# A change to a kernel

A Trainium2 kernel in Tile for eight cores. Each change is traced through the code before it is run; then its result is given, and at the end why.

## The inputs

From the reference program:

~~~python
D_MODEL = 2048
BATCH = 1
SEQ = 1024
DEPTH = 1
N_META = 16
D_ATTN = D_MODEL // 2
D_LRU = D_MODEL // 2
N_HEADS = 8
HEAD_DIM = D_ATTN // (2 * N_HEADS)
V_DIM = 2 * HEAD_DIM
N_LRU_BLOCKS = 8
LRU_BLOCK = D_LRU // N_LRU_BLOCKS
CONV_WIDTH = 4
LRU_C = 8.0
N_BUCKETS = 32
MAX_DISTANCE = 128
Q_BLOCK = 128
NORM_EPS = 1e-6
SUBLN_EPS = 1e-5
D_IN = 4 * D_ATTN + 2 * D_LRU
NEG_INF = -1e30
kernel_name = "hymba_diffattn_rglru_block"
_first_inputs = setup_float32
_narrow_inputs = setup_float32
~~~

The reference program's inputs, by name, type and shape, before any split over the cores:

~~~text
x: bfloat16 [1, 1024, 2048]
meta_tokens: bfloat16 [16, 2048]
rel_bias: bfloat16 [32, 8]
norm_g: bfloat16 [1, 2048]
w_in: bfloat16 [1, 2048, 6144]
conv_w: bfloat16 [1, 4, 1024]
conv_b: bfloat16 [1, 1024]
w_a: bfloat16 [1, 8, 128, 128]
b_a: bfloat16 [1, 1024]
w_x: bfloat16 [1, 8, 128, 128]
b_x: bfloat16 [1, 1024]
lru_lambda: bfloat16 [1, 1024]
lam_q1: bfloat16 [1, 64]
lam_k1: bfloat16 [1, 64]
lam_q2: bfloat16 [1, 64]
lam_k2: bfloat16 [1, 64]
subln_g: bfloat16 [1, 128]
w_out: bfloat16 [1, 2048, 2048]
final_g: bfloat16 [2048]
~~~

## The kernel

This version passes the check below. Lines that stand in the diff are not repeated here, as marked.

~~~python
import math
import numpy as np
from concourse import mybir
import concourse.bass as bass
from concourse.masks import make_identity
BF = mybir.dt.bfloat16
F32 = mybir.dt.float32
ACT = mybir.ActivationFunctionType
ALU = mybir.AluOpType
AX = mybir.AxisListType
G = [list(range(8))]
W8 = ("core_a", "core_b", "hbm")
D = 2048
KT = 16
NM = 16
# ... lines 16 to 21 stand in the diff
        "b_a": (None, W8),
        "b_x": (None, W8),
        "lru_lambda": (None, W8),
        "w_a": (None, W8, None, None),
        "w_x": (None, W8, None, None),
        "w_out": (None, None, W8),
        "final_g": (W8,),
    }
def buckets():
    d = np.arange(128)
    big = 16 + (np.log(np.maximum(d, 1).astype(np.float32) / np.float32(16)) / np.float32(math.log(8.0)) * np.float32(16)).astype(np.int32)
    return np.where(d < 16, d, np.minimum(big, 31))
def kernel(tc, ins, outs):
    nc = tc.nc
    out = outs[0]
    x = ins["x"][0]
    from contextlib import ExitStack
    es = ExitStack()
    with es:
        cst = es.enter_context(tc.sbuf_pool(name="cst", bufs=1))
# ... lines 42 to 51 stand in the diff
            clock[0] += max(0.07, rhs.shape[-1] * 0.000514)
            nc.tensor.matmul(out, lhsT=lhsT, rhs=rhs, start=start, stop=stop)
# ... lines 54 to 62 stand in the diff
        make_identity(nc, ident[:])
        identf = cst.tile([128, 128], F32, name="identf")
        make_identity(nc, identf[:])
        anti = cst.tile([128, 128], BF, name="anti")
        nc.gpsimd.memset(anti[:], 0.0)
        nc.gpsimd.affine_select(out=anti[:], in_=anti[:], compare_op=ALU.not_equal, fill=1.0, base=-127,
                                pattern=[[1, 128]], channel_multiplier=1)
        ones = cst.tile([128, 128], F32, name="ones")
# ... lines 71 to 114 stand in the diff
        rtab = cst.tile([1, 367], BF, name="rtab")
        nc.gpsimd.memset(rtab[:], 0.0)
        nc.gpsimd.memset(rtab[:, 240:367], -1e30)
        bk = buckets()
        for bi in range(31):
            ds_ = np.nonzero(bk == bi)[0]
            lo, hi = 239 - int(ds_[-1]), 240 - int(ds_[0])
            nc.gpsimd.tensor_copy(rtab[:, lo:hi], rb[:, bi:bi + 1].to_broadcast([1, hi - lo]))
        bwin = cst.tile([128, 240], BF, name="bwin")
        rsrc = rtab[:]
        nc.gpsimd.dma_start(out=bwin[:], in_=bass.AP(rsrc.tensor, rsrc.offset, [[rsrc.ap[0][0], 1], [1, 128], [1, 240]]))
        prg = ps.tile([128, 16], BF, name="bk")
        tr(prg[:], pr[0:16, :], ident[0:16, 0:16])
        gcol = cst.tile([128, KT], F32, name="gcol")
        nc.vector.tensor_copy(gcol[:], prg[:])
        def fold_g(s, ns=1, eng=None):
# ... lines 131 to 171 stand in the diff
        Vm = cst.tile([NM, 128], BF, name="Vm")
# ... lines 173 to 195 stand in the diff
            vgs.add(j)
# ... lines 197 to 204 stand in the diff
            a0, b0 = CH[ci]
            yield 0.5
            while any(e[2] == ('l', ci - 1) for e in secs):
                yield 0.5
# ... lines 209 to 216 stand in the diff
            nc.vector.scalar_tensor_tensor(cv, uT[:, s0 + 2:s0 + 2 + n], cw[2], cv, ALU.mult, ALU.add)
# ... lines 218 to 233 stand in the diff
            yield 1.0
            while ci not in gls:
                yield 0.5
# ... lines 237 to 245 stand in the diff
            nc.scalar.activation(a2, a2, ACT.Sqrt)
            nc.vector.scalar_tensor_tensor(tg, tg, 1.0, gl, ALU.add, ALU.mult)
            yield 2.0
# ... lines 249 to 261 stand in the diff
        stage = {}
        def after(j, n):
            while stage.get(j, 9) < n:
                yield 0.3
        def attention(j):
# ... lines 267 to 272 stand in the diff
            for m in range(2):
                S.append(ps.tile([128, 1024], F32, name="s", bufs=2))
                X.append(ps.tile([128, NM], F32, name="bk") if split else None)
            segs = [([S[0][:, c:min(c + 512, N)], S[1][:, c:min(c + 512, N)]], c, min(512, N - c)) for c in range(0, min(N, 1024), 512)]
            if split:
                segs.append(([X[0][:], X[1][:]], 1024, NM))
            wc = max(0, 128 * j - 96)
            win = [(wc, N - wc, 240 - (N - wc))]
            for dst, c, w in segs:
                for m in range(2):
                    pr_ = slice(64 * m, 64 * m + 64)
                    hit = any(max(c, wc) < min(c + w, wc + ww) for wc, ww, _ in win)
                    mm(dst[m], lhsT=qT[pr_, j * 128:(j + 1) * 128], rhs=kT[pr_, c:c + w], start=True, stop=not hit)
            for wc, ww, b0 in win:
                for dst, c, w in segs:
                    lo, hi = max(c, wc), min(c + w, wc + ww)
                    if lo >= hi:
                        continue
                    for m in range(2):
                        mm(dst[m][:, lo - c:hi - c], lhsT=anti[:], rhs=bwin[:, b0 + lo - wc:b0 + hi - wc],
                                         start=False, stop=True)
# ... lines 294 to 300 stand in the diff
                nm = st[:, m:m + 1]
                nc.vector.reduce_max(nm, S[m][:, 0:M], axis=AX.X, negate=True)
                if split:
                    nc.vector.reduce_max(st[:, 4 + m:5 + m], X[m][:], axis=AX.X, negate=True)
                    nc.vector.tensor_tensor(nm, nm, st[:, 4 + m:5 + m], ALU.min)
                if m == 0:
                    yield 0.2 + 1.1 * f
            for m in range(2):
                nm = st[:, m:m + 1]
                e = E[m]
                nc.scalar.activation(e[:, 0:M], S[m][:, 0:M], ACT.Exp, bias=nm, accum_out=st[:, 2 + m:3 + m])
                if split:
                    nc.scalar.activation(e[:, M:N], X[m][:], ACT.Exp, bias=nm, accum_out=st[:, 6 + m:7 + m])
            stage[j] = 1
            yield 0.9 + 2.2 * f
            if split:
                for m in range(2):
                    nc.vector.tensor_tensor(st[:, 2 + m:3 + m], st[:, 2 + m:3 + m], st[:, 6 + m:7 + m], ALU.add)
            l1, l2 = st[:, 2:3], st[:, 3:4]
            nc.vector.reciprocal(st[:, 8:9], l2)
            nc.vector.scalar_tensor_tensor(st[:, 9:10], l1, nlam[:], st[:, 8:9], ALU.mult, ALU.mult)
            P = E[0]
            nc.vector.tensor_scalar(E[1][:, 0:N], E[1][:, 0:N], st[:, 9:10], None, ALU.mult)
            nc.vector.tensor_tensor(P[:, 0:N], E[1][:, 0:N], E[0][:, 0:N], ALU.add)
            nc.vector.scalar_tensor_tensor(st[:, 10:11], l1, 1e-5, l1, ALU.mult, ALU.mult)
            yield 0.9 + 1.0 * f
            yield from after(j - 2, 3)
            PT = wk.tile([128, NT, 128], BF, name="PT")
            PTm = wk.tile([NM, 128], BF, name="PTm")
            b = 0
            while b <= j:
                nb = min(4, j + 1 - b)
                tp = ps.tile([128, 4, 128], BF, name="bk")
                for i in range(nb):
                    tr(tp[:, i, :], P[:, NM + (b + i) * 128:NM + (b + i + 1) * 128], ident[:])
                if b == 0:
                    nc.scalar.copy(PT[:, b:b + nb, :], tp[:, 0:nb, :])
                else:
                    nc.vector.tensor_copy(PT[:, b:b + nb, :], tp[:, 0:nb, :])
                b += nb
            tp = ps.tile([NM, 128], BF, name="bk")
            tr(tp[:], P[:, 0:NM], ident[:])
            nc.vector.tensor_copy(PTm[:], tp[:])
            stage[j] = 2
            yield 1.0
            while j not in vgs:
                yield 0.3
            O = ps.tile([128, 128], F32, name="bk")
            for b in range(j + 1):
                mm(O[:], lhsT=PT[:, b, :], rhs=VG2[:, b, 0, :], start=b == 0, stop=False)
            mm(O[:], lhsT=PTm[:], rhs=Vm[:], start=False, stop=True)
            stage[j] = 3
            yield 0.3
            sq = wk.tile([128, 128], BF, name="sq")
            nc.scalar.activation(sq[:], O[:], ACT.Square, accum_out=st[:, 11:12])
            yield 0.6
            nc.vector.scalar_tensor_tensor(st[:, 12:13], st[:, 11:12], 1.0 / 128, st[:, 10:11], ALU.mult, ALU.add)
            nc.gpsimd.tensor_tensor(st[:, 13:14], st[:, 12:13], mhalf[:], ALU.pow)
# ... lines 359 to 364 stand in the diff
            at = wk.tile([128, 128], BF, name="at")
            nc.vector.tensor_scalar(at[:], tp[:], gsub[:], None, ALU.mult)
# ... lines 367 to 377 stand in the diff
            ci = [i for i, (a, b) in enumerate(CH) if a <= j < b][0]
            o = (j - CH[ci][0]) * 128
            p = ps.tile([128, 256], F32, name="bk")
            for r in range(8):
                mm(p[:], lhsT=rec_all[ci][:, r, o:o + 128], rhs=wo[:, 8 + r, :], start=r == 0, stop=False)
                if r == 3:
                    yield
            for r in range(8):
                mm(p[:], lhsT=att_all[j][:, r, :], rhs=wo[:, r, :], start=False, stop=r == 7)
                if r == 3:
                    yield
            ops[j] = p
        def outpost(j):
            p = ops[j]
            y = wk.tile([128, 256], F32, name="y")
            nc.vector.tensor_tensor(y[:], p[:], xs[:, j, :], ALU.add)
            z = wk.tile([128, 129], F32, name="z")
            sq = wk.tile([128, 256], BF, name="ysq", bufs=1)
            nc.scalar.activation(sq[:], y[:], ACT.Square, accum_out=z[:, 128:129])
            nc.vector.tensor_tensor(z[:, 0:128].bitcast(BF), y[:], fg[:], ALU.mult)
            yield 1.2
            allgather(z_all[j], z[:])
        def final(j):
            st = wk.tile([128, 2], F32, name="fst")
            zf = z_all[j][:]
            nc.vector.reduce_sum(st[:, 0:1], zf[:, :, 128], axis=AX.X)
            nc.vector.tensor_scalar(st[:, 0:1], st[:, 0:1], 1.0 / D, 1e-6, ALU.mult, ALU.add)
            nc.gpsimd.tensor_tensor(st[:, 1:2], st[:, 0:1], mhalf[:], ALU.pow)
            yield 1.0
            zz = z_all[j][:].bitcast(BF)[:, :, 0:256]
            nc.vector.tensor_scalar(zz, zz, st[:, 1:2], None, ALU.mult)
            nc.sync.dma_start(out=out[0, j * 128:(j + 1) * 128, :].rearrange("p (r c) -> p r c", r=8), in_=zz)
        secs = []
        def tick():
            while secs:
                e = min(secs, key=lambda v: v[1])
                if e[1] > clock[0]:
                    break
                try:
                    e[1] = max(e[1], clock[0] - 0.5) + next(e[0])
                except StopIteration:
                    secs.remove(e)
        def skip():
            clock[0] = max(clock[0], min(e[1] for e in secs))
            tick()
        def begin(gen, key):
            secs.append([gen, clock[0] + next(gen), key])
        def need(key):
            while any(e[2] == key for e in secs):
                skip()
        def unit(gen):
# ... lines 429 to 468 stand in the diff
            begin(attention(j), ('a', j))
        def opgen(j):
            yield 0.3
            yield from outpost(j)
            yield 3.5
            yield from final(j)
        def OP(j):
            need(('a', j))
# ... lines 477 to 497 stand in the diff
        nc.vector.tensor_copy(prm[:], prp[:])
        cw = [prm[:, 16 + i:17 + i] for i in range(4)]
        cb = prm[:, 20:21]
        hb = cst.tile([128, 2], F32, name="hb")
        nc.vector.tensor_scalar(hb[:], prm[:, 21:23], 0.5, None, ALU.mult)
        hba, hbx = hb[:, 0:1], hb[:, 1:2]
        sp = cst.tile([128, 4], F32, name="sp")
        nl = prm[:, 23:24]
        nc.vector.scalar_tensor_tensor(sp[:, 0:1], nl, -1.0, nl, ALU.mult, ALU.max)
        nc.scalar.activation(sp[:, 1:2], sp[:, 0:1], ACT.Exp, scale=-1.0)
        nc.scalar.activation(sp[:, 2:3], sp[:, 1:2], ACT.Ln, bias=1.0)
        nc.vector.tensor_scalar(sp[:, 3:4], nl, -1.0, 0.0, ALU.mult, ALU.max)
        sp4 = cst.tile([128, 2], F32, name="sp4")
        nc.vector.scalar_tensor_tensor(sp4[:, 0:1], sp[:, 2:3], 1.0, sp[:, 3:4], ALU.mult, ALU.add)
# ... lines 512 to 520 stand in the diff
        nc.vector.tensor_scalar(gsub[:], sgp[:], 0.4, None, ALU.mult)
        lt = wk.tile([128, 2, 64], F32, name="cv", bufs=1)
        ls = cst.tile([128, 4], F32, name="ls")
        nlam = cst.tile([128, 1], F32, name="nlam")
        for i in range(2):
            nc.vector.tensor_tensor(lt[:, i, :], lams[:, 2 * i, :], lams[:, 2 * i + 1, :], ALU.mult)
# ... lines 527 to 569 stand in the diff
~~~

## The check

Each version is built for the chip and then run in the instruction-level simulator with its race detector on. The run must end, and the outputs must be finite and agree with the reference within bounds. A version can fail by a data race, a semaphore race, a deadlock, NaN or inf, wrong values, a read of memory that it has not written, or a refusal by the build. The simulator fills memory that was never written with NaN and refuses most reads of bytes that still belong to an earlier tile. Tile gives a tile its slot at its first write; tiles of one tag take their slots in the order in which the code first writes them, while other ready work may be reordered; a deadlock over slots is found when the kernel is built.

## Change 1, to the kernel above

~~~diff
--- before.py
+++ after.py
@@ -16,6 +16,7 @@
 NT = 8
 def input_shard_spec():
     return {
+        "x": (None, W8, None),
         "rel_bias": (None, W8),
         "conv_w": (None, None, W8),
         "conv_b": (None, W8),
@@ -42,10 +43,14 @@
         wk = es.enter_context(tc.sbuf_pool(name="wk", bufs=2))
         ps = es.enter_context(tc.psum_pool(name="ps", bufs=4))
         att_all = [cst.tile([128, 8, 128], BF, name=f"att_all{j}") for j in range(NT)]
-        CH = [(0, 2), (2, 5), (5, 8)]
+        CH = [(0, 4), (4, 8)]
         rec_all = [cst.tile([128, 8, (b - a) * 128], BF, name=f"rec_all{i}") for i, (a, b) in enumerate(CH)]
         z_all = [cst.tile([128, 8, 129], F32, name=f"z_all{j}") for j in range(NT)]
-        cc = es.enter_context(tc.collective(replica_groups=G, shared_outs=[t[:] for t in att_all + rec_all + z_all], sems=19))
+        hp = [cst.tile([128, 8, 4, 128], BF, name=f"hp{g}") for g in range(4)]
+        RBA = cst.tile([128, 8, 129], F32, name="RBA")
+        xs = cst.tile([128, 8, 256], BF, name="xs")
+        shared = hp + [RBA, xs] + att_all + rec_all + z_all
+        cc = es.enter_context(tc.collective(replica_groups=G, shared_outs=[t[:] for t in shared], sems=len(shared)))
         sems = list(cc.sems)
         clock = [0.0]
         def mm(out, lhsT, rhs, start, stop):
@@ -54,9 +59,9 @@
         def tr(out, in_, idn):
             clock[0] += 0.08
             nc.tensor.transpose(out, in_, idn)
-        def allgather(dst, src):
+        def allgather(dst, src, **kw):
             s = sems.pop()
-            inc = cc.remote_dma_broadcast_einops(dst[:], src, remote_sem=s, repeat="R p f -> S p R f")
+            inc = cc.remote_dma_broadcast_einops(dst[:], src, remote_sem=s, **(kw or dict(repeat="R p f -> S p R f")))
             cc.wait_inc(s, inc, acquire=[dst[:]])
         es.enter_context(tc.manual_schedule())
         ident = cst.tile([128, 128], BF, name="ident")
@@ -71,44 +76,30 @@
         nc.vector.memset(ones[:], 1.0)
         mhalf = cst.tile([128, 1], F32, name="mhalf")
         nc.vector.memset(mhalf[:], -0.5)
-        xts = {}
-        def load_x(j):
-            t = wk.tile([128, D], BF, name="xt", bufs=5)
-            nc.sync.dma_start(out=t[:], in_=x[j * 128:(j + 1) * 128, :])
-            xts[j] = t
         wt = cst.tile([128, KT, 6, 128], BF, name="wt")
         wv = ins["w_in"][0].rearrange("(k p) (s c) -> p k s c", p=128, s=6)
         def load_w(s):
             nc.sync.dma_start(out=wt[:, :, s, :], in_=wv[:, :, s, bass.ds(pid * 128, 128)])
         pr = cst.tile([24, 128], BF, name="pr")
-        xm = wk.tile([128, D], BF, name="xt", bufs=5)
+        xo = cst.tile([128, D], BF, name="xo")
+        xm = cst.tile([NM, D], BF, name="xm")
         lams = wk.tile([128, 4, 64], BF, name="ta", bufs=1)
         rb_row = cst.tile([1, 32], BF, name="rb_row")
         wa = cst.tile([128, 2, 128], BF, name="wa")
-        nc.scalar.dma_start(out=xm[0:NM, :], in_=ins["meta_tokens"][:, :])
+        nc.sync.dma_start(out=xo[:, 0:1024], in_=x[:, 0:1024])
+        nc.scalar.dma_start(out=xo[:, 1024:2048], in_=x[:, 1024:2048])
         nc.scalar.dma_start(out=pr[0:16, :], in_=ins["norm_g"][0].rearrange("(k p) -> k p", p=128))
+        nc.scalar.dma_start(out=xm[:], in_=ins["meta_tokens"][:, :])
         nc.scalar.dma_start(out=rb_row[:], in_=ins["rel_bias"][:, :].rearrange("a b -> b a"))
-        load_x(0)
-        load_x(1)
         pid = nc.sync.partition_id()
         load_w(1)
         load_w(0)
-        load_x(2)
-        load_x(3)
-        load_x(4)
-        load_w(2)
-        load_w(3)
-        load_w(4)
-        load_w(5)
         nc.gpsimd.dma_start(out=pr[16:20, :], in_=ins["conv_w"][0])
         for i, n in enumerate(["conv_b", "b_a", "b_x", "lru_lambda"]):
             nc.gpsimd.dma_start(out=pr[20 + i:21 + i, :], in_=ins[n][:, :])
         nc.gpsimd.dma_start(out=wa[:, 0, :], in_=ins["w_a"][0, 0])
         nc.gpsimd.dma_start(out=wa[:, 1, :], in_=ins["w_x"][0, 0])
         sg_row = cst.tile([1, 128], BF, name="sg_row")
-        nc.sync.dma_start(out=sg_row[:], in_=ins["subln_g"][:, :])
-        for i, n in enumerate(["lam_q1", "lam_k1", "lam_q2", "lam_k2"]):
-            nc.sync.dma_start(out=lams[:, i, :], in_=ins[n][0].partition_broadcast(128))
         rb = cst.tile([1, 32], F32, name="rb")
         nc.gpsimd.tensor_copy(rb[:], rb_row[:])
         nc.gpsimd.tensor_scalar(rb[:], rb[:], rb[:, 31:32], None, ALU.subtract)
@@ -131,41 +122,41 @@
             for k in range(KT):
                 w_ = wt[:, k, s:s + ns, :]
                 (eng or nc.vector).tensor_scalar(w_, w_, gcol[:, k:k + 1], None, ALU.mult)
-        hT = cst.tile([128, KT, 1040], BF, name="hT")
-        rs = cst.tile([128, NT + 1, 4], F32, name="rs")
-        RB = cst.tile([128, 1040], F32, name="RB")
+        ho = cst.tile([128, 4, 4, 128], BF, name="ho")
+        hm = cst.tile([128, KT, NM], BF, name="hm")
+        rbo = cst.tile([128, 129], F32, name="rbo")
+        RBm = cst.tile([128, NM], F32, name="RBm")
+        rsm = cst.tile([NM, 1], F32, name="rsm")
         junk = cst.tile([128, D // 2], BF, name="junk")
-        def transp(src, n, col, early):
-            for g in range(2):
-                tp = ps.tile([128, 8, 128], BF, name="bk") if not early else ps.tile([128, 16, 128], BF, name="s", bufs=2)
-                for i in range(8):
-                    k = g * 8 + i
-                    tr(tp[:, i, 0:n], src[0:n, k * 128:(k + 1) * 128], ident[0:n, 0:n])
-                dst = hT[:, g * 8:(g + 1) * 8, col:col + n]
-                if g == 0:
-                    nc.scalar.copy(dst, tp[:, 0:8, 0:n])
-                else:
-                    nc.vector.tensor_copy(dst, tp[:, 0:8, 0:n])
-        dgs = {}
-        def stats(src, n, i):
-            ss, r = rs[0:n, i, 0:1], rs[0:n, i, 1:2]
+        def transp_own():
+            for g2 in range(2):
+                tp = ps.tile([128, 2, 4, 128], BF, name="s", bufs=2)
+                for g in range(2):
+                    for i in range(4):
+                        k = (g2 * 2 + g) * 4 + i
+                        tr(tp[:, g, i, :], xo[:, k * 128:(k + 1) * 128], ident[:])
+                    if g == 0:
+                        nc.scalar.copy(ho[:, g2 * 2 + g, :, :], tp[:, g, :, :])
+                    else:
+                        nc.vector.tensor_copy(ho[:, g2 * 2 + g, :, :], tp[:, g, :, :])
+                    allgather(hp[g2 * 2 + g], ho[:, g2 * 2 + g, :, :], repeat="R p k f -> S p R k f")
+        def transp_meta():
+            tp = ps.tile([128, KT, NM], BF, name="bk")
+            for k in range(KT):
+                tr(tp[:, k, :], xm[:, k * 128:(k + 1) * 128], ident[0:NM, 0:NM])
+            nc.vector.tensor_copy(hm[:], tp[:])
+        def stats(src, n, r, rb):
+            st = cst.tile([128, 3], F32, name=f"st{n}")
             for q in range(2):
-                sc, acc = src[0:n, q * 1024:(q + 1) * 1024], rs[0:n, i, 2 + q:3 + q]
-                nc.scalar.activation(junk[0:n, :], sc, ACT.Square, accum_out=acc)
-            yield 2.5
-            nc.vector.tensor_tensor(ss, rs[0:n, i, 2:3], rs[0:n, i, 3:4], ALU.add)
-            nc.vector.tensor_scalar(ss, ss, 1.0 / D, 1e-6, ALU.mult, ALU.add)
-            yield 0.3
-            nc.gpsimd.tensor_tensor(r, ss, mhalf[0:n, :], ALU.pow)
-            yield 1.0
-            dg = wk.tile([128, 128], F32, name="dg", bufs=3)
+                nc.scalar.activation(junk[0:n, :], src[0:n, q * 1024:(q + 1) * 1024], ACT.Square, accum_out=st[0:n, q:q + 1])
+            nc.vector.tensor_tensor(st[0:n, 2:3], st[0:n, 0:1], st[0:n, 1:2], ALU.add)
+            nc.vector.tensor_scalar(st[0:n, 2:3], st[0:n, 2:3], 1.0 / D, 1e-6, ALU.mult, ALU.add)
+            nc.gpsimd.tensor_tensor(r, st[0:n, 2:3], mhalf[0:n, :], ALU.pow)
+            dg = cst.tile([128, 128], F32, name=f"dg{n}")
             nc.vector.tensor_scalar(dg[0:n, 0:n], identf[0:n, 0:n], r, None, ALU.mult)
-            dgs[i] = dg
-        def rowb(n, i, col):
-            dg = dgs[i]
             bp = ps.tile([128, n], F32, name="bk")
             mm(bp[:], lhsT=ones[0:n, :], rhs=dg[0:n, 0:n], start=True, stop=True)
-            nc.scalar.copy(RB[:, col:col + n], bp[:])
+            nc.scalar.copy(rb, bp[:])
         kT = cst.tile([128, 1040], BF, name="kT")
         qT = cst.tile([128, 1024], BF, name="qT")
         VG2 = cst.tile([128, NT, 2, 128], BF, name="VG2")
@@ -173,23 +164,45 @@
         glT = cst.tile([128, 1024], BF, name="glT")
         uT = cst.tile([128, 3 + 1040], BF, name="uT")
         nc.vector.memset(uT[:, 0:3], 0.0)
-        def projT(s, c0, n, evac, pre=None):
-            p = ps.tile([128, n], F32, name="bk")
+        def xT(k, a, b):
+            return hp[k // 4][:, a:b, k % 4, :]
+        def v3(ap):
+            return ap.rearrange("p (t f) -> p t f", f=128)
+        def projT(s, ci, evac):
+            a, b = CH[ci]
+            p = ps.tile([128, b - a, 128], F32, name="bk")
             for k in range(KT):
-                mm(p[:], lhsT=wt[:, k, s, :], rhs=hT[:, k, c0:c0 + n], start=k == 0, stop=k == KT - 1)
+                mm(p[:], lhsT=wt[:, k, s, :], rhs=xT(k, a, b), start=k == 0, stop=k == KT - 1)
                 if k % 4 == 3 and k < KT - 1:
                     yield
-            if pre:
-                pre()
-            evac(p)
+            evac(p[:], RBA[:, a:b, 0:128])
+        def proj_meta(s, dst):
+            p = ps.tile([128, NM], F32, name="bk")
+            for k in range(KT):
+                mm(p[:], lhsT=wt[:, k, s, :], rhs=hm[:, k, :], start=k == 0, stop=k == KT - 1)
+            nc.vector.tensor_tensor(dst, p[:], RBm[:], ALU.mult)
+        def proj_kq():
+            p = [ps.tile([128, 8, 128], F32, name="s", bufs=2) for _ in range(2)]
+            for g in range(4):
+                for m in range(2):
+                    for h in range(2):
+                        for i in range(4):
+                            k = g * 4 + i
+                            mm(p[m][:, h * 4:h * 4 + 4, :], lhsT=wt[:, k, 1 - m, :], rhs=xT(k, h * 4, h * 4 + 4), start=k == 0, stop=k == KT - 1)
+            proj_meta(1, kT[:, 0:NM])
+            for h in range(2):
+                t = slice(h * 4, h * 4 + 4)
+                o = h * 512
+                nc.vector.tensor_tensor(v3(kT[:, NM + o:NM + o + 512]), p[0][:, t, :], RBA[:, t, 0:128], ALU.mult)
+                nc.vector.scalar_tensor_tensor(v3(qT[:, o:o + 512]), p[1][:, t, :], 0.125, RBA[:, t, 0:128], ALU.mult, ALU.mult)
         vgs = set()
         def proj_vg(j):
             p = ps.tile([128, 256], F32, name="bk")
             for k in range(KT):
-                mm(p[:], lhsT=hT[:, k, NM + j * 128:NM + (j + 1) * 128], rhs=wt[:, k, 2:4, :], start=k == 0, stop=k == KT - 1)
+                mm(p[:], lhsT=hp[k // 4][:, j, k % 4, :], rhs=wt[:, k, 2:4, :], start=k == 0, stop=k == KT - 1)
                 if k % 8 == 7 and k < KT - 1:
                     yield
-            nc.vector.tensor_scalar(VG2[:, j, :, :], p[:], rs[:, j, 1:2], None, ALU.mult)
+            nc.vector.tensor_scalar(VG2[:, j, :, :], p[:], RBA[:, j, 128:129], None, ALU.mult)
             tg = wk.tile([128, 128], BF, name="tg")
             nc.scalar.activation(tg[:], VG2[:, j, 1, :], ACT.Tanh, scale=0.5)
             nc.vector.scalar_tensor_tensor(VG2[:, j, 1, :], tg[:], 1.0, VG2[:, j, 1, :], ALU.add, ALU.mult)
@@ -197,8 +210,8 @@
         def proj_vmeta():
             p = ps.tile([NM, 128], F32, name="bk")
             for k in range(KT):
-                mm(p[:], lhsT=hT[:, k, 0:NM], rhs=wt[:, k, 2, :], start=k == 0, stop=k == KT - 1)
-            nc.vector.tensor_scalar(Vm[:], p[:], rs[0:NM, NT, 1:2], None, ALU.mult)
+                mm(p[:], lhsT=hm[:, k, :], rhs=wt[:, k, 2, :], start=k == 0, stop=k == KT - 1)
+            nc.vector.tensor_scalar(Vm[:], p[:], rsm[:], None, ALU.mult)
         hprev = [None]
         hs, gls = {}, {}
         def lru_a(ci):
@@ -209,8 +222,8 @@
             s0 = 0 if ci == 0 else NM + a0 * 128
             s1 = NM + b0 * 128
             n = s1 - s0
-            cv = wk.tile([128, 400], F32, name="cv", bufs=1)[:, 0:n]
-            cvb = wk.tile([128, 400], BF, name="cvb")[:, 0:n]
+            cv = wk.tile([128, 528], F32, name="cv", bufs=1)[:, 0:n]
+            cvb = wk.tile([128, 528], BF, name="cvb")[:, 0:n]
             nc.scalar.activation(cv, uT[:, s0:s0 + n], ACT.Identity, scale=cw[0], bias=cb)
             yield 0.9
             nc.vector.scalar_tensor_tensor(cv, uT[:, s0 + 1:s0 + 1 + n], cw[1], cv, ALU.mult, ALU.add)
@@ -218,16 +231,23 @@
             yield 1.2
             nc.vector.scalar_tensor_tensor(cvb, uT[:, s0 + 3:s0 + 3 + n], cw[3], cv, ALU.mult, ALU.add)
             yield 0.8
-            pa = ps.tile([128, n], F32, name="bk")
-            mm(pa[:], lhsT=wa[:, 0, :], rhs=cvb, start=True, stop=True)
-            px = ps.tile([128, n], F32, name="bk")
-            mm(px[:], lhsT=wa[:, 1, :], rhs=cvb, start=True, stop=True)
-            ta = wk.tile([128, 400], F32, name="ta", bufs=1)[:, 0:n]
-            ti = wk.tile([128, 400], F32, name="ti", bufs=1)[:, 0:n]
-            nc.scalar.activation(ta, pa[:], ACT.Tanh, scale=0.5, bias=hba)
-            nc.scalar.activation(ti, px[:], ACT.Tanh, scale=0.5, bias=hbx)
+            m0 = n - 512
+            pa = ps.tile([128, 512], F32, name="bk")
+            mm(pa[:], lhsT=wa[:, 0, :], rhs=cvb[:, m0:n], start=True, stop=True)
+            px = ps.tile([128, 512], F32, name="bk")
+            mm(px[:], lhsT=wa[:, 1, :], rhs=cvb[:, m0:n], start=True, stop=True)
+            ta = wk.tile([128, 528], F32, name="ta", bufs=1)[:, 0:n]
+            ti = wk.tile([128, 528], F32, name="ti", bufs=1)[:, 0:n]
+            nc.scalar.activation(ta[:, m0:n], pa[:], ACT.Tanh, scale=0.5, bias=hba)
+            nc.scalar.activation(ti[:, m0:n], px[:], ACT.Tanh, scale=0.5, bias=hbx)
+            if m0:
+                pm = ps.tile([128, 2, NM], F32, name="bk")
+                mm(pm[:, 0, :], lhsT=wa[:, 0, :], rhs=cvb[:, 0:m0], start=True, stop=True)
+                mm(pm[:, 1, :], lhsT=wa[:, 1, :], rhs=cvb[:, 0:m0], start=True, stop=True)
+                nc.scalar.activation(ta[:, 0:m0], pm[:, 0, :], ACT.Tanh, scale=0.5, bias=hba)
+                nc.scalar.activation(ti[:, 0:m0], pm[:, 1, :], ACT.Tanh, scale=0.5, bias=hbx)
             yield 1.0
-            a = wk.tile([128, 400], F32, name="a", bufs=1)[:, 0:n]
+            a = wk.tile([128, 528], F32, name="a", bufs=1)[:, 0:n]
             nc.scalar.activation(a, ta, ACT.Exp, scale=m4, bias=m4)
             nc.scalar.activation(ta, ta, ACT.Tanh, scale=p4, bias=p4)
             nc.vector.scalar_tensor_tensor(ti, ti, 1.0, cvb, ALU.add, ALU.mult)
@@ -237,9 +257,9 @@
             gl = gls[ci]
             nr = (b0 - a0) * 128
             off = n - nr
-            tg = wk.tile([128, 400], BF, name="tgl", bufs=1)[:, 0:nr]
+            tg = wk.tile([128, 528], BF, name="tgl", bufs=1)[:, 0:nr]
             nc.scalar.activation(tg, gl, ACT.Tanh, scale=0.5)
-            a2 = wk.tile([128, 400], F32, name="cv", bufs=1)[:, 0:n]
+            a2 = wk.tile([128, 528], F32, name="cv", bufs=1)[:, 0:n]
             nc.vector.tensor_tensor(a2, a, a, ALU.mult)
             nc.vector.scalar_tensor_tensor(a2, a2, 1.0, ta, ALU.add, ALU.mult)
             yield 1.2
@@ -249,13 +269,13 @@
             if ci == 0:
                 nc.vector.memset(a2[:, 0:1], 1.0)
             nc.vector.scalar_tensor_tensor(ti, ti, 0.5, a2, ALU.mult, ALU.mult)
-            h = wk.tile([128, 400], F32, name="hs", bufs=1)[:, 0:n]
+            h = wk.tile([128, 528], F32, name="hs", bufs=1)[:, 0:n]
             nc.vector.tensor_tensor_scan(h, a, ti, 0.0 if hprev[0] is None else hprev[0], ALU.mult, ALU.add)
             yield 1.0
             hl = wk.tile([128, 1], F32, name="hl")
             nc.vector.tensor_copy(hl[:], h[:, n - 1:n])
             hprev[0] = hl[:]
-            rc = wk.tile([128, 384], BF, name="rc")[:, 0:nr]
+            rc = wk.tile([128, 512], BF, name="rc")[:, 0:nr]
             nc.vector.scalar_tensor_tensor(rc, h[:, off:off + nr], 0.5, tg, ALU.mult, ALU.mult)
             yield 0.9
             allgather(rec_all[ci], rc)
@@ -267,6 +287,8 @@
             L = 128 * (j + 1)
             stage[j] = 0
             yield from after(j - 1, 1)
+            yield from after(j - 2, 2)
+            yield from after(j - 4, 4)
             N = L + NM
             split = N > 1024
             S, X = [], []
@@ -294,7 +316,6 @@
             yield 0.3
             M = min(N, 1024)
             f = N / 1040
-            yield from after(j - 2, 2)
             st = wk.tile([128, 16], F32, name="ast", bufs=4)
             E = [wk.tile([128, 1040], BF, name=f"e{m}") for m in range(2)]
             for m in range(2):
@@ -359,6 +380,7 @@
             yield 1.2
             an = wk.tile([128, 128], BF, name="an")
             nc.vector.scalar_tensor_tensor(an[:], O[:], st[:, 13:14], VG2[:, j, 1, :], ALU.mult, ALU.mult)
+            stage[j] = 4
             yield 0.7
             tp = ps.tile([128, 128], BF, name="bk")
             tr(tp[:], an[:], ident[:])
@@ -367,11 +389,9 @@
             yield 0.5
             allgather(att_all[j], at[:])
         wo = cst.tile([128, KT, 256], BF, name="wo")
-        xs = cst.tile([128, NT, 256], BF, name="xs")
         fg = cst.tile([128, 256], BF, name="fg")
         def load_out():
             nc.sync.dma_start(out=wo[:], in_=ins["w_out"][0].rearrange("(k p) c -> p k c", p=128))
-            nc.sync.dma_start(out=xs[:], in_=x.rearrange("(t p) d -> p t d", p=128)[:, :, bass.ds(pid * 256, 256)])
             nc.sync.dma_start(out=fg[:], in_=ins["final_g"][:].partition_broadcast(128))
         ops = {}
         def outproj(j):
@@ -429,40 +449,15 @@
             for _ in gen:
                 tick()
             tick()
-        def cols(ci, meta):
+        def U(ci):
             a, b = CH[ci]
-            return (0 if ci == 0 and meta else NM + a * 128), NM + b * 128
-        def X(j):
-            if j not in xts:
-                load_x(j)
-            transp(xts[j], 128, NM + j * 128, j < 3)
-            tick()
-        def ST(j):
-            begin(stats(xts[j], 128, j), ('s', j))
-        def RBS(ci):
-            for j in range(*CH[ci]):
-                need(('s', j))
-            if ci == 0:
-                need(('s', NT))
-                rowb(NM, NT, 0)
-            for j in range(*CH[ci]):
-                rowb(128, j, NM + j * 128)
-        def U(ci):
-            p0, p1 = cols(ci, True)
-            unit(projT(4, p0, p1 - p0, lambda p: nc.vector.tensor_tensor(uT[:, 3 + p0:3 + p1], p[:], RB[:, p0:p1], ALU.mult)))
+            unit(projT(4, ci, lambda p, r: nc.vector.tensor_tensor(v3(uT[:, 3 + NM + a * 128:3 + NM + b * 128]), p, r, ALU.mult)))
             begin(lru_a(ci), ('l', ci))
         def GL(ci):
-            c0, c1 = cols(ci, False)
-            gl = glT[:, c0 - NM:c1 - NM]
+            a, b = CH[ci]
+            gl = glT[:, a * 128:b * 128]
             gls[ci] = gl
-            unit(projT(5, c0, c1 - c0, lambda p: nc.vector.tensor_tensor(gl, p[:], RB[:, c0:c1], ALU.mult)))
-        def K(ci):
-            p0, p1 = cols(ci, True)
-            unit(projT(1, p0, p1 - p0, lambda p: nc.vector.tensor_tensor(kT[:, p0:p1], p[:], RB[:, p0:p1], ALU.mult), lambda: RBS(ci)))
-        def Q(ci):
-            c0, c1 = cols(ci, False)
-            unit(projT(0, c0, c1 - c0, lambda p: nc.vector.scalar_tensor_tensor(
-                qT[:, c0 - NM:c1 - NM], p[:], 0.125, RB[:, c0:c1], ALU.mult, ALU.mult)))
+            unit(projT(5, ci, lambda p, r: nc.vector.tensor_tensor(v3(gl), p, r, ALU.mult)))
         def VG(j):
             unit(proj_vg(j))
         def A(j):
@@ -477,21 +472,17 @@
             need(('l', [i for i, (a, b) in enumerate(CH) if a <= j < b][0]))
             unit(outproj(j))
             begin(opgen(j), ('o', j))
-        transp(xm, NM, 0, True)
-        begin(stats(xm, NM, NT), ('s', NT))
-        X(0)
-        X(1)
-        ST(0)
-        fold_g(0, 2)
-        ST(1)
-        K(0)
-        X(2)
-        Q(0)
-        X(3)
-        ST(2)
-        X(4)
-        ST(3)
-        ST(4)
+        transp_own()
+        for s_ in (4, 2, 3, 5):
+            nc.vector.memset(wt[:, 0, s_, 0:1], 0.0)
+            load_w(s_)
+        transp_meta()
+        fold_g(1)
+        stats(xo, 128, rbo[:, 128:129], rbo[:, 0:128])
+        allgather(RBA, rbo[:])
+        allgather(xs, xo[:].rearrange("p (s c) -> p s c", s=8), rearrange="R p S f -> S p R f")
+        fold_g(0)
+        stats(xm, NM, rsm[:], RBm[:])
         prp = ps.tile([128, 24], BF, name="bk")
         tr(prp[:], pr[:], ident[0:24, 0:24])
         prm = cst.tile([128, 24], F32, name="prm")
@@ -512,9 +503,11 @@
         nc.vector.tensor_scalar(sp4[:, 1:2], sp4[:, 0:1], -4.0, None, ALU.mult)
         nc.vector.tensor_scalar(sp4[:, 0:1], sp4[:, 0:1], 4.0, None, ALU.mult)
         p4, m4 = sp4[:, 0:1], sp4[:, 1:2]
-        K(1)
-        Q(1)
-        fold_g(2, 2)
+        nc.sync.dma_start(out=sg_row[:], in_=ins["subln_g"][:, :])
+        for i, n in enumerate(["lam_q1", "lam_k1", "lam_q2", "lam_k2"]):
+            nc.sync.dma_start(out=lams[:, i, :], in_=ins[n][0].partition_broadcast(128))
+        load_out()
+        proj_kq()
         sgp = ps.tile([128, 1], BF, name="bk")
         tr(sgp[:], sg_row[:], ident[0:1, 0:1])
         gsub = cst.tile([128, 1], F32, name="gsub")
@@ -527,43 +520,28 @@
         nc.vector.reduce_sum(ls[:, 0:2], lt[:], axis=AX.X)
         nc.scalar.activation(ls[:, 2:4], ls[:, 0:2], ACT.Exp)
         nc.vector.scalar_tensor_tensor(nlam[:], ls[:, 3:4], -0.2, ls[:, 2:3], ALU.add, ALU.subtract)
+        for j in range(8):
+            A(j)
+        fold_g(4)
+        proj_meta(4, uT[:, 3:3 + NM])
+        U(0)
+        U(1)
         proj_vmeta()
         VG(0)
-        A(0)
-        load_x(5)
-        load_x(6)
-        load_x(7)
-        load_out()
         VG(1)
-        fold_g(4, 2)
+        fold_g(5)
+        GL(0)
         VG(2)
-        A(1)
-        U(0)
-        GL(0)
-        A(2)
         VG(3)
-        U(1)
-        A(3)
+        GL(1)
         VG(4)
-        GL(1)
-        X(5)
-        ST(5)
-        A(4)
-        X(6)
-        ST(6)
-        X(7)
-        ST(7)
-        K(2)
-        Q(2)
-        A(5)
-        U(2)
-        GL(2)
-        A(6)
         VG(5)
+        OP(0)
         VG(6)
+        OP(1)
         VG(7)
-        A(7)
-        for j in range(8):
+        OP(2)
+        for j in range(3, 8):
             OP(j)
         while secs:
             skip()
~~~

### Trace

1. Hunks, in order.
- x: becomes sequence-sharded, so each core's x is [128, 2048].
- CH: becomes two chunks of 512 rows. Shared outputs become hp (4), RBA, xs, att_all (8), rec_all (2) and z_all (8); the semaphore count follows `len(shared)`.
- allgather: takes other einops patterns.
- Loads: load_x goes; xo and xm are cst tiles; the loads of s = 2..5, sg_row and lams move later.
- Norm: hT, rs and RB give way to ho/hp, hm, rbo/RBA, RBm and rsm; transp_own, transp_meta and stats are rewritten.
- Projections: projT, proj_meta, proj_kq, proj_vg and proj_vmeta read hp, hm and RBA.
- lru_a: wk tiles grow from 400 to 528 columns; gate matmuls split into 512 + 16.
- attention: `after(j - 2, 2)` moves earlier, `after(j - 4, 4)` is added, stage 4 is set after `an`.
- Output: xs comes from the exchange.
- Driver: X, ST, RBS, K, Q and cols go; the order of work and the fold_g calls are rewritten.

2. Are there enough semaphores? Allgathers issued: hp 4, RBA 1, xs 1, att 8, rec 2, z 8 = 24. `len(shared)` = 4 + 2 + 8 + 2 + 8 = 24. Each `sems.pop()` gives a fresh one. Closed.

3. Do the exchanges put data where it is read? hp[g] gets `"R p k f -> S p R k f"` from ho[:, g] of shape [128, 4, 128], so hp[g][:, R, i, :] is the transpose of core R's rows for feature block 4g+i. xT(k, a, b) reads hp[k//4][:, a:b, k%4, :], which matches. xs gets `"R p S f -> S p R f"` from xo viewed as [128, 8, 256], so xs[:, j, :] holds token block j in the core's own 256 columns, as outpost reads it. RBA[:, j, 0:128] is the row broadcast and RBA[:, j, 128:129] the per-token scale, both written by stats into rbo before `allgather(RBA, rbo[:])`. Each has a writer, and `wait_inc(..., acquire=[dst[:]])` stands before the readers.

4. stats: r for meta is rsm [16, 1], for tokens rbo[:, 128:129]. GpSimd's pow touches SBUF only. The mm of ones by dg gives r along the free axis; ScalarE copies it into rbo[:, 0:128] or RBm. Nothing is read before it is written.

5. PSUM. proj_kq takes two "s" tiles of [128, 8, 128] F32 = 4 KiB, two banks each, so "s" has 4 banks and "bk" 4: eight in all. Each matmul writes 4*128 = 512 fp32, one bank, as the Trainium skill's PSUM page demands. The start at k = 0 clears its own bank only, since h = 0 and h = 1 lie in different banks. In lru_a, pm has two starts in one bank, but each is a complete one-matmul group, so clearing the bits loses no partial sum. In transp_own ScalarE copies g = 0 while PE may go on to g = 1 in the same bank; Tile orders two engines within one bank. No conflict found.

6. lru_a indices. ci = 0: s0 = 0, s1 = 528, n = 528, m0 = 16; it reads uT[0:531]. Writers: the memset for 0:3, `proj_meta(4, uT[:, 3:3 + NM])` for 3:19, U(0) for 19:531. ci = 1: s0 = 528, n = 512, m0 = 0, reads uT[528:1043]; U(1) writes 531:1043. Single-buffered tags a, ta, ti are safe because lru_a(1) yields until ('l', 0) has left secs, which happens after GL(0) sets gls[0]. lams in tag "ta" and lt in tag "cv" are consumed before U(0) is begun. Covered.

7. Can the attentions hang, now that A(0)..A(7) are all begun before any VG? att 0 and att 1 reach stage 2 and spin on `while j not in vgs`. att 2 passes `after(0, 2)`, issues its exps, stops at `after(0, 3)`. att 3 passes `after(1, 2)`, stops at `after(1, 3)`. att 4 stops at `after(2, 2)`. U(0), U(1) and VG do not need them, so VG(0) releases att 0 and the chain moves.
Slots: e0/e1 (2) are reused after stage 2 of j-2, when the transposes reading P have been issued; PT (2) after stage 3; "ast" (4) after stage 4, which `after(j - 4, 4)` now guards. S of j+1 follows the exps of j. All four close.

8. "bk" pressure: O lives from stage 3 to `an`, about 2.1 us of clock; a VG tile is live during its unit, an outproj tile until `outpost` reads it; tp is consumed in the same step; att 7 adds two X tiles for about 1.6 us. Two X, an O, a unit tile and a tp would be five against four slots. That coincidence depends on clock values. X7 starts no earlier than stage[5] = 2, O5 follows after a `yield 1.0`, so an overlap is conceivable, but a cycle is not shown. It stays a minor risk.

9. Weight loads. `nc.vector.memset(wt[:, 0, s_, 0:1], 0.0)` followed by load_w(s_) creates a write-after-write edge that delays the DMA; load_w rewrites the whole of slice s_, so the zero is gone. s = 4, 2, 3, 5 are all loaded, and 1 and 0 earlier.

10. Who multiplies each slice by norm_g? hp and hm carry raw x transposed, so g enters only by `w_ = wt[:, k, s:s + ns, :]` times gcol, with ns = 1 by default. Calls removed: fold_g(0, 2), fold_g(2, 2), fold_g(4, 2). Calls present: `fold_g(1)`, `fold_g(0)`, `fold_g(4)`, `fold_g(5)`. Slices folded: {0, 1, 4, 5}. Slices 2 and 3 are in no call: the driver runs U(1), `proj_vmeta()`, `VG(0)` with nothing between, and the printed lines around sgp, lt and nlam hold no fold either.
proj_vmeta reads wt[:, k, 2, :] and proj_vg reads `wt[:, k, 2:4, :]`. The evacuation multiplies by RBA[:, j, 128:129] or rsm, the rms scale alone. So V, Vm and the attention gate are computed without norm_g.

11. Does anything cancel that? g varies along the contracted feature axis k*128+p, so the sub-norm, which rescales per token, cannot undo it. Only a norm_g of all ones would hide it. The setup code is not printed; the kernel's loading and folding of norm_g suggests that g is not constant, without proving it. The results stay finite: the weights are loaded bytes and no scale is degenerate.

12. Remaining places. SBUF: hp at 32 KiB replaces hT at 32.5 KiB; five xt slots (20 KiB) go; xo, xm, ho, RBA and xs add about 20 KiB, with xs merely moved; rec_all keeps 16 KiB. No large growth. Removed names (hT, RB, rs, dgs, xts, cols) have no printed user left. v3 views of kT, qT, uT and glT split 512 columns into 4×128, matching p and RBA[:, a:b, 0:128].

13. Weighing: the missing fold of slices 2 and 3 holds on every schedule and damages V and the gate in every attention block. The bk coincidence of step 8 would come first, at build, but is only possible. Forecast: the build and run should end, with finite outputs that disagree with the reference, unless norm_g happens to be ones.

Verdict before the run: it gives wrong values (chance of passing: 10 in 100).

### Result

The version read memory that it had not written, or went out of bounds.

~~~text
concourse.bass_interp.WorkerFailure: Worker process crashed during simulation: 1 (exit code 1), 2 (exit code 1), 3 (exit code 1), 4 (exit code 1), 5 (exit code 1), 6 (exit code 1), 7 (exit code 1), 8 (exit code 1)
Worker 1 raised RuntimeError: Attempt to read data for sbuf tensor glT_228 (id: 57) accessed memory that's uninitialized
(The other workers' errors are in this exception's `raised`, and on stderr.)
~~~

## Trying a fix

Worker 1 reads `glT_228` before any write; glT's only writer is GL's evacuation. GL stores `gls[ci] = gl` first, and projT(5) yields after k = 3, 7 and 11, where unit ticks. The change puts U(1), `proj_vmeta()`, VG(0) and VG(1) between U(0) and GL(0), so lru_a(0), whose earlier yields total 5.4, is likely already polling `while ci not in gls`. It passes inside the unit and issues its Tanh of glT[:, 0:512] before the evacuation. The key must follow the write; moving it below `unit` covers both chunks and keeps the new order. VG announces correctly: `while j not in vgs` opens after VG2's writes. Behind this stands step 10's separate fault, slices 2 and 3 never folded; one `fold_g(2, 2)` before `proj_vmeta()` restores it.

~~~diff
--- before.py
+++ after.py
@@ -457,6 +457,6 @@
             a, b = CH[ci]
             gl = glT[:, a * 128:b * 128]
+            unit(projT(5, ci, lambda p, r: nc.vector.tensor_tensor(v3(gl), p, r, ALU.mult)))
             gls[ci] = gl
-            unit(projT(5, ci, lambda p, r: nc.vector.tensor_tensor(v3(gl), p, r, ALU.mult)))
         def VG(j):
             unit(proj_vg(j))
@@ -527,4 +527,5 @@
         U(0)
         U(1)
+        fold_g(2, 2)
         proj_vmeta()
         VG(0)
~~~

Each Tanh of glT now follows its chunk's evacuation in code order, and V, Vm and the gate regain norm_g. No tile is added. lru_a(0) resumes about one to two clock units later, which moves lru_a(1)'s two gate tiles against attention 7's X tiles; by a rough recount they come after the X tiles are read, so four bk slots should do. That coincidence and some unseen race in the exchanges remain the main risks. Chance of passing: 80 in 100.

The patched version passed the check.

The run confirms that both edits together pass the check; the patched version was not run on a chip. The moved `gls[ci] = gl` cures the fault and keeps the new order of work. Storing the key inside the `evac` callback, after the write, would do as well. No run tested `fold_g(2, 2)` alone, nor the forecast's clock estimate.

## Why change 1 failed

A key that a generator polls promises only what was issued before it was set. Here that follows from the code: the issue order is the program order that Tile sees, so a read issued ahead of its only writer waits for nothing.

In the passing kernel the order of the two lines was the same, but GL(0) followed U(0) at once: the last yield of its `projT` came after 12 × 0.13 = 1.6 of its own matmuls, far below what `lru_a(0)` needs before it polls.

A chip would be harmed too: the tanh would take stale SBUF bytes (not run).

The trace in hindsight. Step 6 closed too early with "Covered". Its claim about the tags holds: `lru_a(1)` waits until ('l', 0) has left secs, which happens "after GL(0) sets gls[0]". But it never asked whether that assignment means that `glT` has been written. It checked the writers of `uT` byte by byte but not that of `gl`, although the order was printed. Step 12 looked at `glT` only as a view, and step 7 followed the gates of the attentions only.

Steps 10 and 11 name a second fault that the printed lines support. The patched version folds slices 2 and 3, so it lacks that fault. Its effect on the values was not run by itself, since the read stopped the first run. Step 13 therefore ranked first a fault that the run never reached. The slot risk of step 8 did not occur at build, in the failing version or in the patched one.

To carry over. When a change moves a generator's producer later, check that the flag its consumer polls is set after the producing instruction is issued, and count the yields at which a tick can slip the consumer in between.
